# A change to a kernel

A Trainium2 kernel in raw Bass. Each change is traced through the code before it is run; then its result is given, and at the end why.

## The inputs

From the reference program:

~~~python
D_MODEL = 1024
BATCH = 1
SEQ = 2048
DEPTH = 1
CHUNK = 64
Q_BLOCK = 128
D_MIX = D_MODEL
D_ATTN = D_MIX // 2
D_RWKV = D_MIX - D_ATTN
DH_A = 64
DV_A = 2 * DH_A
H_A = D_ATTN // DV_A
ROT_DIM = DH_A // 4
ROPE_THETA = 500000.0
QK_NORM_EPS = 1e-6
SUBLN_EPS = 1e-5
RWKV_HEAD = 64
H_R = D_RWKV // RWKV_HEAD
DECAY_LORA = 64
AAA_LORA = 64
GATE_LORA = 128
LN_X_EPS = 64e-5
RWKV_COLS = 3 * D_RWKV + DECAY_LORA + AAA_LORA + GATE_LORA
D_IN = 3 * D_ATTN + RWKV_COLS
N_GROUPS = 4
EXPERTS_PER_GROUP = 8
N_EXPERTS = N_GROUPS * EXPERTS_PER_GROUP
TOP_K = 2
D_EXPERT = 512
MOE_BLOCK = 128
NORM_EPS = 1e-6
kernel_name = 'hymba_diffattn_rwkv7_hmoe_block'
_drawn_inputs = setup_inputs
def setup_inputs(seed: int = 0) -> dict:
    key = jax.random.key(seed)
    ks = iter(jax.random.split(key, 32))
    f32 = jnp.float32
    L = DEPTH
    nrm = lambda shape, sc: jax.random.normal(next(ks), shape, f32) * sc
    uni = lambda shape, lo, hi: jax.random.uniform(next(ks), shape, f32, lo, hi)
    return {
        'x': nrm((BATCH, SEQ, D_MODEL), 1.0),
        'ln1_g': 1.0 + nrm((L, D_MODEL), 0.02),
        'w_in': nrm((L, D_MODEL, D_IN), D_MODEL ** -0.5),
        'q_norm_g': 1.0 + nrm((L, DH_A), 0.02),
        'k_norm_g': 1.0 + nrm((L, DH_A), 0.02),
        'lambda_q1': nrm((L, DH_A), 0.1),
        'lambda_k1': nrm((L, DH_A), 0.1),
        'lambda_q2': nrm((L, DH_A), 0.1),
        'lambda_k2': nrm((L, DH_A), 0.1),
        'subln_g': 1.0 + nrm((L, DV_A), 0.02),
        'shift_mu': uni((L, RWKV_COLS), 0.0, 1.0),
        'w0': uni((L, D_RWKV), -6.5, -1.5),
        'w_lora_up': nrm((L, DECAY_LORA, D_RWKV), 0.1),
        'a0': nrm((L, D_RWKV), 0.1),
        'a_lora_up': nrm((L, AAA_LORA, D_RWKV), AAA_LORA ** -0.5),
        'g_lora_up': nrm((L, GATE_LORA, D_RWKV), GATE_LORA ** -0.5),
        'k_k': 0.85 + nrm((L, D_RWKV), 0.02),
        'k_a': 1.0 + nrm((L, D_RWKV), 0.02),
        'r_k': nrm((L, D_RWKV), 0.1),
        'ln_x_g': 1.0 + nrm((L, D_RWKV), 0.02),
        'ln_x_b': nrm((L, D_RWKV), 0.02),
        'w_out': nrm((L, D_MIX, D_MODEL), D_MIX ** -0.5),
        'ln2_g': 1.0 + nrm((L, D_MODEL), 0.02),
        'w_router_group': nrm((L, D_MODEL, N_GROUPS), D_MODEL ** -0.5),
        'b_router_group': nrm((L, N_GROUPS), 0.01),
        'w_router_expert': nrm((L, D_MODEL, N_EXPERTS), D_MODEL ** -0.5),
        'b_router_expert': nrm((L, N_EXPERTS), 0.01),
        'w_exp_gate': nrm((L, N_EXPERTS, D_MODEL, D_EXPERT), D_MODEL ** -0.5),
        'w_exp_up': nrm((L, N_EXPERTS, D_MODEL, D_EXPERT), D_MODEL ** -0.5),
        'w_exp_down': nrm((L, N_EXPERTS, D_EXPERT, D_MODEL), D_EXPERT ** -0.5),
    }
def setup_inputs(seed=0):
    import zlib
    import numpy as np
    out = dict(_drawn_inputs(seed))
    spreads = {}
    factors = {'k_norm_g': 8.992,
     'lambda_q1': 64.0,
     'w_lora_up': 2.739,
     'a0': 2.672,
     'k_k': 10.58,
     'k_a': 3.524,
     'ln_x_g': 9.498,
     'ln_x_b': 3.942,
     'b_router_group': 18.569,
     'b_router_expert': 13.527,
     'q_norm_g': 2.687,
     'lambda_k2': 3.045,
     'subln_g': 4.393,
     'ln2_g': 3.472}
    for name, (base, spread) in spreads.items():
        noise = np.random.default_rng([zlib.crc32(name.encode()), seed]).standard_normal(out[name].shape)
        drawn = base * np.exp(spread * noise) if base else spread * noise
        out[name] = __import__('jax').numpy.asarray(drawn.astype(out[name].dtype))
    for name, factor in factors.items():
        out[name] = (out[name] * factor).astype(out[name].dtype)
    return out
~~~

## The kernel

This version passes the check below. Parts that the changes do not touch are left out, as marked.

~~~python
from contextlib import ExitStack
import concourse.bass as bass
from concourse import mybir
import numpy as np
F32 = mybir.dt.float32
I32 = mybir.dt.int32
U32 = mybir.dt.uint32
ACT = mybir.ActivationFunctionType
ALU = mybir.AluOpType
AX = mybir.AxisListType.X
P = 128
D = 1024
S = 2048
KC = D // P
GT = 256
# ... lines 16 to 21 left out
NPAIR = 4
C = 64
NCH = S // C
CPG = GT // C
ROW = 5 * C + 1
N_IN = 3 * DA + RW
NE = 32
# ... lines 29 to 31 left out
NB = 2 * S // BT + 2 * NE
# ... lines 33 to 40 left out
class Pool:
    def __init__(self, nc, ctx, tag):
        self.nc, self.ctx, self.tag = nc, ctx, tag
    def sb(self, name, shape, dt=F32):
        return self.ctx.enter_context(self.nc.sbuf_tensor(f"{self.tag}_{name}", shape, dt))
    def ps(self, name, shape, dt=F32):
        return self.ctx.enter_context(self.nc.psum_tensor(f"{self.tag}_{name}", shape, dt))
    def sem(self, name):
        return self.ctx.enter_context(self.nc.semaphore(f"{self.tag}_{name}"))
class Count:
    def __init__(self, sem, turn, per):
        self.sem, self.turn, self.per, self.n = sem, turn, per, 0
# ... lines 53 to 64 left out
def middle(ap, n):
    return ap.unsqueeze(1).broadcast_to([ap.shape[0], n, ap.shape[1]])
# ... lines 67 to 88 left out
XT = GT // P
def project(nc, io, dr, first_head):
    with ExitStack() as ctx:
# ... lines 92 to 96 left out
        ident = m.sb("ident", [P, P])
# ... lines 98 to 110 left out
        za = m.sb("za", [P, 2, GT])
        cz = m.sb("cz", [P, GT])
        dec = m.sb("dec", [P, 3, GT])
# ... lines 114 to 117 left out
        kmod = m.sb("kmod", [P, GT])
        rk = m.sb("rk", [P, GT])
        bon = m.sb("bon", [P, GT])
        st = m.sb("st", [P, CPG, ROW])
# ... lines 122 to 133 left out
        s_first = m.sem("first")
# ... lines 135 to 142 left out
        s_xs = m.sem("xs")
# ... lines 144 to 160 left out
        s_apart = m.sem("apart")
# ... lines 162 to 165 left out
        s_act = m.sem("act")
        s_dve = m.sem("dve")
        o_st, o_bon, o_g, o_q, o_v = (m.sem(n) for n in ("o_st", "o_bon", "o_g", "o_q", "o_v"))
        block = ctx.enter_context(nc.Block())
# ... lines 170 to 234 left out
        def _(pool):
            with pool.Fori(0, NG) as g:
                pool.wait_ge(s_cs, 16 * g + 16)
                for p in range(8):
                    pool.wait_ge(s_qn, 8 * g + p + 3)
                    pool.wait_ge(s_qo, 8 * g + p + 1)
                    pool.tensor_tensor(m1[:, p % 2, :], qn[:, p % 2, :], cosin[:, 0, :], ALU.mult).then_inc(s_m1, 1)
# ... lines 242 to 304 left out
        def _(act):
# ... lines 306 to 326 left out
            with act.Fori(0, NG) as g:
                ch = Count(s_act, g + 1, XT)
                na = 0
                for j, (kind, i) in enumerate(MAIN):
# ... lines 331 to 354 left out
                    if 5 <= j <= 14 and j % 3 == 2:
# ... lines 356 to 359 left out
                        act.activation(dec[:, 2, :], cz[:, :], ACT.Exp, scale=E_HALF).then_inc(s_dec, 1)
                    for what, p in AUX_A[j]:
                        act.wait_ge(s_aa, NA * g + na + 1)
                        src = aux_a[na % 2][:, 0:GT]
# ... lines 364 to 379 left out
        def _(dve):
# ... lines 381 to 398 left out
            def group(g, half):
                ch = Count(s_dve, g, 2 * RT - 14 + 4 * 7 + 8 * 3)
                def chunked(ap):
                    return ap.rearrange("p (c n) -> p c n", n=C)
                nd = 0
                for j, (kind, i) in enumerate(MAIN):
# ... lines 405 to 408 left out
                    if kind == "mix":
                        u = ubuf[:, j % 2, :]
                        if j < 2:
                            dst = lo[:, j, :]
                        else:
                            dst = krv[:, (j - 2) // 3 % 2, (j - 2) % 3, :]
# ... lines 415 to 428 left out
                    for what, p in AUX_A[j]:
                        ready = NA * g + ORDER_A.index((what, p)) + 3
                        if what == "kk":
# ... lines 432 to 435 left out
                            link(dve, ch, dve.tensor_tensor(kk[:, p % 2, :], kk[:, p % 2, :], kn[:, :], ALU.mult))
                            dve.wait_ge(s_dec, 4 * g + p + 1)
                            dve.wait_ge(o_st, 64 * g + 16 * p + 16)
                            link(dve, ch, dve.tensor_tensor(za[:, 1, :], kk[:, p % 2, :], za[:, 1, :], ALU.mult))
# ... lines 440 to 447 stand in the diff
                            dve.wait_ge(s_aa_free, ready)
                            link(dve, ch, dve.reciprocal(qrr[:, p % 2, :], qrr[:, p % 2, :]))
                            gain = ncol[:, 12 + HEADS[p] // 4:13 + HEADS[p] // 4]
                            dve.scalar_tensor_tensor(qn[:, p % 2, :], qr[:, p % 2, :], gain, qrr[:, p % 2, :],
                                                     ALU.mult, ALU.mult).then_inc(s_qn, 1)
                    for what, p in AUX_D[j]:
                        dve.wait_ge(s_ad, ND * g + nd + 1)
                        src = aux_d[nd % 2][:, 0:GT]
                        nd += 1
                        dve.wait_ge(o_bon, 64 * g + 16 * p + 16)
                        dve.tensor_tensor(bon[:, :], src, krv[:, p % 2, 2, :], ALU.mult).then_inc(s_ad_free, 1)
                    for p in TURNS[j]:
# ... lines 460 to 463 left out
                        dve.sem_inc(s_apart, 1)
# ... lines 465 to 473 left out
                    for what, p in AUX_A[j]:
                        if what == "w":
# ... lines 476 to 482 left out
                            dve.tensor_tensor(za[:, 0, :], cz[:, :], za[:, 0, :], ALU.subtract).then_inc(s_scan, 1)
# ... lines 484 to 530 left out
def attend(nc, io, dr, keep):
    with ExitStack() as ctx:
        m = Pool(nc, ctx, "at")
        qT = [keep["first_head"][:, 0, :], m.sb("qT1", [P, S])]
        kT = [keep["first_head"][:, 1, :], m.sb("kT1", [P, S])]
        vh = [m.sb(f"vh{x}", [P, NT, P]) for x in range(2)]
        ident = m.sb("ident", [P, P])
# ... lines 538 to 553 left out
        s_const = m.sem("const")
# ... lines 555 to 570 left out
        s_dve = m.sem("dve")
        block = ctx.enter_context(nc.Block())
        STEPS = attention_steps()
        def after(eng, sem, n):
# ... lines 575 to 577 left out
        def _(sp):
            def load(h):
                x = h % 2
                after(sp, s_sc, NU_H * (h - 1))
                if h > 0:
                    sp.dma_start(qT[x][:, :], dr["qk"][h]).then_inc(s_ld[x], 16)
                    sp.dma_start(kT[x][:, :], dr["qk"][h + H_A]).then_inc(s_ld[x], 16)
                after(sp, s_pv, NU_H * (h - 1))
                sp.dma_start(vh[x][:, :, :], dr["v"][:, h * P:(h + 1) * P].rearrange("(t p) n -> p t n", p=P))\
                    .then_inc(s_ldv[x], 16)
            for dst, src in ((lams[:, :, :], io["lams"]), (mask[:, :, :], io["c_mask"]), (ident[:, :], io["c_ident"])):
                sp.dma_start(dst, src).then_inc(s_const, 16)
            load(0)
            for h in range(1, H_A):
                load(h)
        @block.tensor
        def _(pe):
# ... lines 595 to 633 left out
        def _(act):
            act.wait_ge(s_lam, 3)
            act.activation(lam[:, 2:4], lam[:, 0:2], ACT.Exp).then_inc(s_lam, 1)
            for kind, u in STEPS:
                if kind == "soft":
                    (t, s), w = UNITS[u], width(u)
                    act.wait_ge(s_mx, u + 1)
                    after(act, s_pd, u + 1 - RE)
                    for c in range(2):
                        ins = act.activation(e[:, u % RE, c, 0:w], sc[u % 2][:, c, 0:w], ACT.Exp,
                                             bias=nmx[:, t % RE, c, s:s + 1], accum_out=sums[:, t % RE, c, s:s + 1])
                    ins.then_inc(s_exp, 1)
                if kind == "maxima":
                    t = u
                    n = t % NT // 4 + 1
                    act.wait_ge(s_df, t + 1)
                    act.activation(f[:, t % RE, :, 0:n], f[:, t % RE, :, 0:n], ACT.Exp).then_inc(s_f, 1)
                if kind == "turn":
                    w = width(u)
                    act.wait_ge(s_tr, u + 1)
                    after(act, s_pv, u - 1)
                    act.activation(pt[:, u % 2, 0:w], ptp[u % 2][:, 0:w], ACT.Copy).then_inc(s_pt, 1)
        @block.gpsimd
        def _(pool):
            for kind, u in STEPS:
                if kind == "scale":
                    (t, s), w = UNITS[u], width(u)
                    pool.wait_ge(s_cf, t + 1)
                    after(pool, s_pd, u - 1)
                    pool.tensor_scalar(tt[:, u % 2, 0:w], e[:, u % RE, 1, 0:w], cf[:, t % RE, 1, s:s + 1], None,
                                       ALU.mult).then_inc(s_t, 1)
        @block.vector
        def _(dve):
            dve.wait_ge(s_const, 48)
            pairs = lams[:, :, :].rearrange("p (a b) n -> p a b n", b=2)
            dve.tensor_tensor(pairs[:, :, 0, :], pairs[:, :, 0, :], pairs[:, :, 1, :], ALU.mult).then_inc(s_lam, 2)
            dve.wait_ge(s_lam, 2)
            dve.tensor_reduce(lam[:, 0:2], pairs[:, :, 0, :], AX, ALU.add).then_inc(s_lam, 1)
# ... lines 672 to 678 left out
            for kind, u in STEPS:
# ... lines 680 to 700 left out
                if kind == "combine":
                    (t, s), w = UNITS[u], width(u)
                    dve.wait_ge(s_t, u + 1)
                    after(dve, s_tr, u - 3)
# ... lines 705 to 707 left out
                if kind == "out":
                    t = u
                    dve.wait_ge(s_pv, last_unit(t) + 1)
# ... lines 711 to 723 stand in the diff
    return {key: n + 1 for n, key in enumerate(order)}
def recur(nc, io, dr, keep, ahead):
    with ExitStack() as ctx:
# ... lines 727 to 751 stand in the diff
        s_const = m.sem("const")
        s_ld = [m.sem(f"ld{n}") for n in range(LOADS)]
        s_pe = m.sem("pe")
# ... lines 755 to 769 stand in the diff
                a, b, c, d = d, a, c, b
# ... lines 771 to 778 stand in the diff
            ahead(sp)
            for c in range(LOADS, NCH):
# ... lines 781 to 929 stand in the diff
        def _(dve):
            def add(name, c, new, src, old):
                dve.wait_ge(s_pe, on_pe[name, c])
                dve.tensor_tensor(new[:, :, :], src, old[:, :, :], ALU.add).then_inc(s_dve, 1)
            def turn(k):
                S_, B_, A_, N_ = k, k + 1, k + 2, k + 3
                ba, bb, bc, bd = banks(k)
                if live(N_):
# ... lines 938 to 951 stand in the diff
                    add("r6", B_, q3, bb[:, :, LO], q2)
                if live(S_):
                    dve.wait_ge(s_dve, on_dve["s3", S_])
                    dve.tensor_tensor(state[1 - S_ % 2][:, :, :], ds_[:, :, :],
# ... lines 956 to 974 stand in the diff
class Early:
    def __init__(self, nc, io, dr, keep, ctx):
        m = Pool(nc, ctx, "me")
        self.dr, self.blank = dr, io["c_blank"]
        self.before = m.sb("before", [P, P])
# ... lines 980 to 987 left out
        self.ident = keep["ident"]
# ... lines 989 to 992 left out
        self.s_const, self.s_wout, self.s_blank = m.sem("const"), m.sem("wout"), m.sem("blank")
# ... lines 994 to 1003 left out
        for n, src in enumerate((self.dr["bonus"], self.dr["g"])):
            sp.dma_start(self.bg[:, T % 2, n], src[:, :, T * GT:(T + 1) * GT].rearrange("a p n -> p a n"))\
                .then_inc(self.s_bg[T % 2], 16)
    def ahead(self, sp):
        sp.dma_start(self.dr["table"].rearrange("(p n) w -> p (n w)", p=P), self.blank).then_inc(self.s_blank, 16)
        for dst, src in self.consts:
            sp.dma_start(dst, src).then_inc(self.s_const, 16)
# ... lines 1011 to 1013 left out
class Weights:
    def __init__(self, nc, io, res, ctx):
        m = Pool(nc, ctx, "ew")
        self.io = io
# ... lines 1018 to 1022 left out
    def gate_up(self, sp, e, x):
        for n, src in enumerate((self.io["w_exp_gate"], self.io["w_exp_up"])):
            sp.dma_start(self.wgu[x][:, :, n, :], src[0, e].rearrange("a (k p) n -> p (a k) n", p=P)).then_inc(self.s_wi[x], 16)
    def down(self, sp, e, x):
        sp.dma_start(self.wd[x], self.io["w_exp_down"][0, e].rearrange("a (k p) n -> p (a k) n", p=P)).then_inc(self.s_wo[x], 16)
def merge(nc, io, dr, keep, early, weights):
    with ExitStack() as ctx:
        m = Pool(nc, ctx, "mg")
        w_out, w_rt, b_rt, cols, subln, ident, mean2, giota, eiota, bg = (
            early.w_out, early.w_rt, early.b_rt, early.cols, early.subln, early.ident, early.mean2, early.giota,
            early.eiota, early.bg)
        s_const, s_wout, s_bg, N_CONST = early.s_const, early.s_wout, early.s_bg, early.n_const
        before, ones, caps, bnum = early.before, early.ones, early.caps, early.bnum
# ... lines 1036 to 1047 left out
        st = m.sb("st", [P, 3, XT])
# ... lines 1049 to 1067 left out
        whole = m.sb("whole", [P, 2, NE], I32)
# ... lines 1069 to 1073 left out
        left = m.sb("left", [P, 2, NE])
# ... lines 1075 to 1095 left out
        s_apart = m.sem("apart")
# ... lines 1097 to 1104 left out
        block = ctx.enter_context(nc.Block())
# ... lines 1106 to 1153 left out
        def _(pool):
            pool.iota(ids[:, :], [[P, NT]], base=0, channel_multiplier=1).then_inc(s_ids, 1)
            pool.wait_ge(s_ids, 1)
            pool.tensor_scalar(rec[:, :, :, 0], wide(ids[:, :], 2), 0.0, None, ALU.add).then_inc(s_tok, 1)
            pool.wait_ge(s_tok, 1)
            pool.wait_ge(early.s_blank, 16)
            for tile in range(NT):
                pool.wait_ge(s_place, tile + 1)
                for n in range(2):
                    pool.indirect_dma_start(dr["table"], bass.IndirectOffsetOnAxis(slot[:, tile, n:n + 1], 0),
                                            rec[:, tile, n, :], None).then_inc(o_sc, 16)
            pool.wait_ge(o_sc, 16 * 2 * NT)
            pool.wait_ge(s_seat, 1)
            seats = dr["table"].rearrange("(n t) w -> n (t w)", t=BT)
            for n in range(2):
                pool.indirect_dma_start(keep["tb"][:, n, :, :].rearrange("p t w -> p (t w)"), None, seats,
                                        bass.IndirectOffsetOnAxis(keep["seat"][:, n:n + 1], 0)).then_inc(keep["s_tb"][n], 16)
# ... lines 1171 to 1471 left out
def experts(nc, io, dr, keep, weights):
    with ExitStack() as ctx:
        m = Pool(nc, ctx, "ex")
        wgu, wd, s_wi, s_wo = weights.wgu, weights.wd, weights.s_wi, weights.s_wo
        ident, cols = keep["ident"], keep["cols"]
# ... lines 1477 to 1481 left out
        rows = m.sb("rows", [P, 2 * P], U32)
# ... lines 1483 to 1497 left out
        py = m.ps("py", [P, 512])
# ... lines 1499 to 1519 left out
        s_apart = m.sem("apart")
        s_apart_pe = m.sem("apart_pe")
        block = ctx.enter_context(nc.Block())
# ... lines 1523 to 1531 left out
        def _(sp):
            def refill(i, q):
                n, first = blocks_of(sp, 4 * i + q - 2)
                sp.wait_ge(s_pgu, first + n)
                weights.gate_up(sp, bass.ds(EPG * q + i, 1), q % 2)
                sp.wait_ge(s_py, first + n)
                weights.down(sp, bass.ds(EPG * q + i, 1), q % 2)
            for q in range(2, 4):
                refill(0, q)
            with sp.Fori(1, EPG) as i:
                for q in range(4):
                    refill(i, q)
# ... lines 1544 to 1604 left out
        def _(pe):
# ... lines 1606 to 1665 left out
            n, first = blocks_of(pe, 2 * i)
            rest(i, 0, n, first)
            turn(i, 0, n, first)
            n, first = blocks_of(pe, 2 * i + 1)
# ... lines 1670 to 1674 left out
        def _(act):
            def silu(b):
                act.wait_ge(s_pgu, b + 1)
                act.activation(sg[:, :], pgu[:, 0, :], ACT.Silu).then_inc(s_sg, 1)
            def copy_h(b):
                act.wait_ge(s_phT, b + 1)
                act.activation(hT[:, :, :], phT[:, 0:2 * P].rearrange("p (a n) -> p a n", n=P), ACT.Copy).then_inc(s_hT, 1)
            for n in range(2):
                act.wait_ge(s_tb[n], 16)
                act.activation(tg[:, n], middle(tb[:, n, :, 1], PARTS), ACT.Copy).then_inc(s_tg, 1)
            for n in range(2):
                act.wait_ge(s_ptg, n + 1)
                act.activation(gates[:, n * P:(n + 1) * P], ptab[:, n, 1, 0:P], ACT.Copy).then_inc(s_gates, 1)
            act.sem_inc(s_hT, 1)
            silu(0)
            more = pairs(act)
            with act.Fori(0, more) as i:
                for n in range(2):
                    b = 2 * i + n
                    copy_h(b)
                    silu(b + 1)
            copy_h(2 * more)
            silu(2 * more + 1)
            copy_h(2 * more + 1)
        @block.vector
        def _(dve):
            gain = cols[:, PC_LN2:PC_LN2 + KC].rearrange("p (h k) -> p k h", h=2)
            def copy_x():
                dve.tensor_tensor(xT[:, :, :].rearrange("p k (h t) -> p k h t", t=BT),
                                  px[:, :, :].rearrange("p k (h t) -> p k h t", t=BT),
                                  gain.unsqueeze(3).broadcast_to([P, 4, 2, BT]), ALU.mult).then_inc(s_xT, 1)
# ... lines 1706 to 1710 left out
            def add(b, x, turn):
                dve.wait_ge(s_py, b + 1)
                dve.wait_ge(s_acc[x], 16 * turn + 16)
                dve.wait_ge(o_y, 16 * b + 16)
                dve.scalar_tensor_tensor(yb[x][:, :], py[:, :], gates[:, bass.ds(b, 1)], acc[x][:, :],
                                         ALU.mult, ALU.add).then_inc(s_yb, 1)
# ... lines 1717 to 1726 left out
            for n in range(2):
                dve.wait_ge(s_pte, n + 1)
                dve.tensor_copy(rows[:, n * P:(n + 1) * P], ptab[:, n, 0, 0:P]).then_inc(s_rows, 1)
# ... lines 1730 to 1753 left out
        keep = {
            "rec": m.sb("rec", [P, NT, 2, 2]),
            "slot": m.sb("slot", [P, NT, 2], U32),
            "seat": m.sb("seat", [P, 2], U32),
            "blocks": m.sb("blocks", [P, 2, NE], I32),
            "turns": m.sb("turns", [P, 1], I32),
            "first_head": m.sb("first_head", [P, 2, S]),
        }
        project(nc, io, dr, keep["first_head"])
        keep["ident"], keep["cols"] = m.sb("ident", [P, P]), m.sb("cols", [P, PC_N])
# ... lines 1764 to 1776 left out
def constants():
# ... lines 1778 to 1787 left out
    ones2 = np.kron(np.eye(2), np.ones((64, 64))).astype(np.float32)
    mask = np.zeros((P, 2, P), np.float32)
    mask[::64, 0, 0:C] = -1e30
    mask[::64, 1, C:] = 1.0
    row, col = np.arange(P)[:, None] % C, np.arange(C)[None, :]
    one = lambda a: a.astype(np.float32)
# ... lines 1794 to 1799 stand in the diff
    reset[:, ::C] = 0.0
    return {"c_ident": np.eye(P, dtype=np.float32), "c_ones2": ones2, "c_cosin": cosin,
            "c_reset": reset, "c_mean2": ones2 / 64,
            "c_giota": np.ascontiguousarray(np.broadcast_to(np.arange(NE, dtype=np.float32) // EPG, (P, NE))),
            "c_eiota": np.ascontiguousarray(np.broadcast_to(np.arange(NE, dtype=np.float32).reshape(NE // EPG, EPG).T.reshape(-1), (P, NE))),
            "c_before": np.triu(np.ones((P, P), np.float32), 1), "c_ones": np.ones((P, P), np.float32),
            "c_caps": np.ascontiguousarray(np.broadcast_to(np.stack(
                [S * np.arange(NE), S // BT * np.arange(NE) - SEATS]).astype(np.float32), (P, 2, NE))),
# ... lines 1808 to 1814 stand in the diff
    def col(name):
        a = np.asarray(inputs[name])[0]
        return a.reshape(-1, P).T
    arrays = {n: np.ascontiguousarray(inputs[n]) for n in
              ("w_in", "w_lora_up", "a_lora_up", "g_lora_up", "w_out", "w_exp_gate", "w_exp_up", "w_exp_down")}
    x = np.asarray(inputs["x"])[0]
    arrays["x"] = np.concatenate([x, np.zeros((2 * GT, D), x.dtype)])
    twice = lambda n: np.concatenate([np.asarray(inputs[n])[0]] * 2).reshape(P, 1)
    arrays["cols"] = np.ascontiguousarray(np.concatenate(
# ... lines 1824 to 1834 left out
    io = {n: nc.dram_tensor(f"in_{n}", a.shape, mybir.dt.from_np(a.dtype), kind="ExternalInput").ap()
          for n, a in arrays.items()}
# ... lines 1837 to 1840 left out
~~~

## The check

Each version is built for the chip and then run in the instruction-level simulator with its race detector on. The run must end, and the outputs must be finite and agree with the reference within bounds. A version can fail by a data race, a semaphore race, a deadlock, NaN or inf, wrong values, a read of memory that it has not written, or a refusal by the build. The simulator fills memory that was never written with NaN and refuses most reads of bytes that still belong to an earlier tile. The race detector takes semaphore waits and drains, with what follows from them, as order. Queue order serves between TensorE's matmuls and transposes, except in the row-tile case below; on another engine it does not order a compute instruction's write after an earlier compute instruction's read, whatever the distance. It also counts as data races, when nothing orders them, two engines on one PSUM bank and 32-partition quadrant, reads included; two matmuls from different row tiles of one tiling mode into one bank and quadrant; and two Pool instructions in which different Q7 cores both read or both write the same 16 partitions, the cores being counted from each operand's start partition. A wait on an engine's compute instruction covers its earlier compute instructions. Most reads of SBUF or PSUM bytes last written under another tensor's name are refused, padding included.

## Change 1, to the kernel above

~~~diff
--- before.py
+++ after.py
@@ -440,8 +440,9 @@
                             dve.scalar_tensor_tensor(st[:, :, 0:C], chunked(kk[:, p % 2, :]), -1.0,
                                                      chunked(dec[:, 1, :]), ALU.mult, ALU.mult)
                             dve.tensor_tensor(st[:, :, C:2 * C], chunked(r), chunked(dec[:, 0, :]), ALU.mult)
-                            dve.tensor_tensor(st[:, :, 2 * C:3 * C], chunked(za[:, 1, :]), chunked(dec[:, 2, :]), ALU.mult)
-                            dve.tensor_tensor(st[:, :, 3 * C:4 * C], chunked(kmod[:, :]), chunked(dec[:, 2, :]), ALU.mult)
+                            for x, left in enumerate((za[:, 1, :], kmod[:, :])):
+                                at = 2 + (x if p < NPAIR // 2 else 1 - x)
+                                dve.tensor_tensor(st[:, :, at * C:(at + 1) * C], chunked(left), chunked(dec[:, 2, :]), ALU.mult)
                             dve.tensor_copy(st[:, :, 4 * C:5 * C], chunked(v))
                             dve.tensor_copy(st[:, :, 5 * C:5 * C + 1], chunked(dec[:, 0, :])[:, :, C - 1:C]).then_inc(s_prep, 1)
                         if what == "norm":
@@ -711,13 +712,12 @@
                     h, i = t // NT, t % NT
                     dve.tensor_copy(keep["o"][:, i, h * P:(h + 1) * P], op[t % 2][:, 0:P]).then_inc(s_o, 1)
             ch.end("attend, VectorE")
-PE_TURN = (("s1", 0), ("gl", 3), ("r1", 2), ("gb", 3), ("s2", 0), ("r5", 1), ("r2q", 2), ("r2p", 2), ("s3", 0), ("r6", 1),
-           ("tok", 2), ("r3q", 2), ("r3l", 2), ("r7", 1), ("y1", 0), ("r4", 2), ("y2", 0), ("r8", 1), ("s0", 1), ("gk", 2))
-ACT_TURN = (("s1", 0), ("r1", 2), ("s2", 0), ("r5", 1), ("r2p", 2), ("tok", 2), ("r3l", 2), ("r7", 1), ("y", 0))
-DVE_TURN = (("gl", 3), ("gb", 3), ("w0", 3), ("r2q", 2), ("s3", 0), ("r6", 1), ("st", 0), ("r3q", 2), ("r4", 2), ("r8", 1),
-            ("gk", 2))
+PE_TURN = (("s1", 0), ("gl", 3), ("r1", 2), ("gbk", 3), ("s2", 0), ("r5", 1), ("r2", 2), ("s3", 0), ("r6", 1), ("tok", 2),
+           ("r3q", 2), ("r3l", 2), ("r7", 1), ("y1", 0), ("r4", 2), ("y2", 0), ("r8", 1), ("s0", 1))
+ACT_TURN = (("s1", 0), ("r1", 2), ("sa", 0), ("r5", 1), ("r2", 2), ("tok", 2), ("r3l", 2), ("r7", 1), ("y", 0))
+DVE_TURN = (("gl", 3), ("gbk", 3), ("sa", 0), ("r2", 2), ("s3", 0), ("r6", 1), ("st", 0), ("r3q", 2), ("r4", 2), ("r8", 1))
 AHEAD = 3
-RINGS = {"gl": 3, "gb": 4, "gk": 2, "tbk": 2, "tv": 3}
+RINGS = {"gl": 3, "g": 4, "tbk": 2, "sv": 3}
 LOADS = 5
 def counts(turn):
     order = [(name, k + ahead) for k in range(-AHEAD, NCH) for name, ahead in turn if 0 <= k + ahead < NCH]
@@ -727,25 +727,22 @@
         m = Pool(nc, ctx, "rw")
         cin = [m.sb(f"cin{n}", [P, NPAIR, ROW]) for n in range(LOADS)]
         eye = m.sb("eye", [P, C])
-        mgb = m.sb("mgb", [P, 2 * C])
-        mgk = m.sb("mgk", [P, 2 * C])
+        mgbk = m.sb("mgbk", [P, 2, 2 * C])
         mgl = m.sb("mgl", [P, 3, C])
+        ident = keep["ident"]
         gl = [m.sb(f"gl{n}", [P, NPAIR, 3, C]) for n in range(RINGS["gl"])]
-        old = keep["first_head"].rearrange("p a (n x y) -> p (a n) x y", x=NPAIR, y=2 * C)
-        gb = [old[:, n] for n in range(4)]
-        gk = [old[:, n] for n in range(4, 6)]
-        tbk = [old[:, n] for n in range(6, 8)]
-        tv = [m.sb(f"tv{n}", [P, NPAIR, C]) for n in range(RINGS["tv"])]
-        w0 = [m.sb(f"w0{n}", [P, NPAIR, C]) for n in range(2)]
+        old = keep["first_head"].rearrange("p a s -> p (a s)").rearrange("p (n r q c) -> p n r q c", n=4, r=2, q=NPAIR)
+        g = [old[:, n] for n in range(RINGS["g"])]
+        tbk = [m.sb(f"tbk{n}", [P, NPAIR, 2 * C]) for n in range(RINGS["tbk"])]
+        sv = [m.sb(f"sv{n}", [P, NPAIR, 2 * C]) for n in range(RINGS["sv"])]
+        w2 = [m.sb(f"w2{n}", [P, NPAIR, 3 * C]) for n in range(2)]
         q5 = [m.sb(f"q5{n}", [P, NPAIR, C]) for n in range(2)]
         state = [m.sb(f"state{n}", [P, NPAIR, C]) for n in range(2)]
-        w2 = m.sb("w2", [P, NPAIR, 2 * C])
-        w4 = m.sb("w4", [P, NPAIR, 2 * C])
+        w4 = m.sb("w4", [P, NPAIR, 2, C])
         l8 = m.sb("l8", [P, NPAIR, C])
         q0, q1, q2, q3 = (m.sb(f"q{n}", [P, NPAIR, C]) for n in range(4))
         ty = [m.sb(f"ty{n}", [P, NPAIR, 2 * C]) for n in range(2)]
         sa0 = m.sb("sa0", [P, NPAIR, C])
-        sa = m.sb("sa", [P, NPAIR, C])
         ds_ = m.sb("ds", [P, NPAIR, C])
         y = keep["y"]
         ps = [m.ps(f"ps{n}", [P, NPAIR, 4 * C]) for n in range(4)]
@@ -755,15 +752,20 @@
         s_act = m.sem("act")
         s_dve = m.sem("dve")
         s_init = m.sem("init")
-        s_apart = m.sem("apart")
+        s_w0 = m.sem("w0_done")
         block = ctx.enter_context(nc.Block())
         on_pe, on_act, on_dve = counts(PE_TURN), counts(ACT_TURN), counts(DVE_TURN)
         HALVES = [slice(0, C), slice(C, P)]
         LO, HI, PAIR = slice(0, C), slice(C, 2 * C), slice(0, 2 * C)
+        W0, PAIR2 = slice(2 * C, 3 * C), slice(2 * C, 4 * C)
         def live(c):
             return 0 <= c < NCH
-        def token_half(p, r):
-            return HALVES[r] if p < NPAIR // 2 else HALVES[1 - r]
+        def first(p):
+            return p % 2 == 0
+        def whole(couple):
+            return couple.rearrange("p a n -> p (a n)").rearrange("p (r q n) -> p r q n", r=2, q=NPAIR)
+        def split(ap):
+            return ap.rearrange("p (r q) n -> p r q n", r=2)
         def banks(k):
             a, b, c, d = 0, 1, 2, 3
             for _ in range(k + AHEAD):
@@ -771,8 +773,7 @@
             return ps[a], ps[b], ps[c], ps[d]
         @block.sync
         def _(sp):
-            for dst, src in ((eye[:, :], io["c_eye"]), (mgb[:, :], io["c_mgb"]), (mgk[:, :], io["c_mgk"]),
-                             (mgl[:, :, :], io["c_mgl"])):
+            for dst, src in ((eye[:, :], io["c_eye"]), (mgbk[:, :, :], io["c_mgbk"]), (mgl[:, :, :], io["c_mgl"])):
                 sp.dma_start(dst, src).then_inc(s_const, 16)
             for c in range(LOADS):
                 sp.dma_start(cin[c][:, :, :], dr["chunks"][c]).then_inc(s_ld[c], 16)
@@ -781,149 +782,191 @@
                 sp.wait_ge(s_pe, on_pe["y1", c - LOADS])
                 sp.wait_ge(s_dve, on_dve["st", c - LOADS])
                 sp.dma_start(cin[c % LOADS][:, :, :], dr["chunks"][c]).then_inc(s_ld[c % LOADS], 16)
+        @block.gpsimd
+        def _(pool):
+            for c in range(NCH):
+                pool.wait_ge(s_dve, on_dve["gbk", c])
+                for h in range(2):
+                    rows = HALVES[h]
+                    ins = pool.tensor_tensor(split(w2[c % 2][rows, :, W0]), g[c % RINGS["g"]][rows, :, 2 * h:2 * h + 2, LO],
+                                             eye[rows, :].unsqueeze(1).unsqueeze(1).broadcast_to([C, 2, 2, C]), ALU.add)
+                ins.then_inc(s_w0, 1)
         @block.tensor
         def _(pe):
-            A, R, B, K, V = (slice(n * C, (n + 1) * C) for n in range(5))
-            AR = slice(0, 2 * C)
+            A, R, V = slice(0, C), slice(C, 2 * C), slice(4 * C, 5 * C)
+            AR, BK = slice(0, 2 * C), slice(2 * C, 4 * C)
             def product(out, lhs, rhs, start=True, stop=True):
                 return pe.matmul(out, lhs, rhs, start=start, stop=stop)
-            def every(*products):
-                for j in range(NPAIR // 2):
-                    for f in products:
-                        for p in (j, j + NPAIR // 2):
-                            for r in range(2):
-                                ins = f(p, HALVES[r], token_half(p, r))
-                ins.then_inc(s_pe, 1)
-            def first(p):
-                return p % (NPAIR // 2) == 0
+            def heads():
+                for q in range(2):
+                    for p in (q, q + 2):
+                        for r in range(2):
+                            yield p, r, HALVES[r], HALVES[p // 2], HALVES[1 - p // 2], 2 * r + p % 2
+            def features(r):
+                return slice(r * C, (r + 1) * C)
+            def b_of(p):
+                return slice(2 * C, 3 * C) if p < 2 else slice(3 * C, 4 * C)
             def turn(k):
                 S_, B_, A_, N_ = k, k + 1, k + 2, k + 3
                 ba, bb, bc, bd = banks(k)
                 xs, xa, xn = cin[S_ % LOADS], cin[A_ % LOADS], cin[N_ % LOADS]
+                ga, gn, gs = (g[c % RINGS["g"]] for c in (A_, N_, S_))
                 if live(S_):
                     if S_ > 0:
                         pe.wait_ge(s_dve, on_dve["st", S_ - 1])
                     pe.wait_ge(s_pe, on_pe["s0", S_])
-                    every(lambda p, r, t: product(ba[t, p, LO], xs[r, p, A], state[S_ % 2][r, p, :], False, not first(p)))
+                    for p, r, f, t, u, j in heads():
+                        ins = product(ba[t, j, LO], xs[f, p, A], state[S_ % 2][f, p, :], False, not first(p))
+                    ins.then_inc(s_pe, 1)
                 if live(N_):
                     pe.wait_ge(s_ld[N_ % LOADS], 16 * (N_ // LOADS) + 16)
                     if live(k):
                         pe.wait_ge(s_dve, on_dve["r8", k])
-                    every(lambda p, r, t: product(bb[t, p, LO], xn[r, p, A], xn[r, p, B]))
+                    for p, r, f, t, u, j in heads():
+                        ins = product(bb[t, j, LO], xn[f, p, A], xn[f, p, b_of(p)])
+                    ins.then_inc(s_pe, 1)
                 if live(A_):
-                    pe.wait_ge(s_dve, on_dve["w0", A_])
+                    pe.wait_ge(s_dve, on_dve["gbk", A_])
                     if live(k - 1):
                         pe.wait_ge(s_act, on_act["y", k - 1])
                     elif live(k + 1):
                         pe.wait_ge(s_act, on_act["tok", k + 1])
-                    g, u = gl[A_ % RINGS["gl"]], gb[A_ % RINGS["gb"]]
-                    every(lambda p, r, t: product(bc[t, p, LO], g[t, p, 0, :], u[t, p, LO]),
-                          lambda p, r, t: product(bc[t, p, HI], u[t, p, LO], g[t, p, 0, :]))
+                    l = gl[A_ % RINGS["gl"]]
+                    for p, r, f, t, u, j in heads():
+                        product(bc[t, j, HI], l[t, j, 0, :], ga[t, r, p, LO])
+                        ins = product(bc[t, j, LO], ga[t, r, p, LO], l[t, j, 0, :])
+                    ins.then_inc(s_pe, 1)
                 if live(N_):
-                    if live(k + 1):
-                        pe.wait_ge(s_dve, on_dve["gk", k + 1])
-                    every(lambda p, r, t: product(bd[t, p, PAIR], xn[r, p, B], xn[r, p, AR]))
+                    for p, r, f, t, u, j in heads():
+                        ins = product(whole(bd)[:, r, p, :], xn[f, p, BK], xn[f, p, AR])
+                    ins.then_inc(s_pe, 1)
                 if live(S_):
                     pe.wait_ge(s_dve, on_dve["r8", S_])
                     pe.wait_ge(s_act, on_act["s1", S_])
-                    every(lambda p, r, t: product(ba[t, p, LO], q5[S_ % 2][t, p, :], sa0[t, p, :]))
+                    for p, r, f, t, u, j in heads():
+                        ins = product(ba[t, j, LO], q5[S_ % 2][t, j, :], sa0[t, j, :])
+                    ins.then_inc(s_pe, 1)
                 if live(B_):
                     pe.wait_ge(s_dve, on_dve["r4", B_])
                     if live(N_):
                         pe.wait_ge(s_dve, on_dve["gl", N_])
-                    g1 = gl[B_ % RINGS["gl"]]
-                    every(lambda p, r, t: product(bb[r, p, LO], q2[t, p, :], eye[t, :]),
-                          lambda p, r, t: product(bb[r, p, HI], g1[t, p, 1, :], q2[t, p, :]))
+                    l = gl[B_ % RINGS["gl"]]
+                    for p, r, f, t, u, j in heads():
+                        product(bb[f, p, LO], q2[t, j, :], eye[t, :])
+                        ins = product(bb[f, p, HI], l[t, j, 1, :], q2[t, j, :])
+                    ins.then_inc(s_pe, 1)
                 if live(A_):
                     pe.wait_ge(s_act, on_act["r1", A_])
-                    every(lambda p, r, t: product(bc[t, p, LO], w2[t, p, HI], w0[A_ % 2][t, p, :]))
+                    pe.wait_ge(s_w0, A_ + 1)
                     if live(N_):
-                        pe.wait_ge(s_dve, on_dve["gb", N_])
-                    elif live(B_):
-                        pe.wait_ge(s_dve, on_dve["gk", B_])
-                    every(lambda p, r, t: product(bd[t, p, LO], w2[t, p, HI], w2[t, p, LO]),
-                          lambda p, r, t: product(bd[t, p, HI], w2[t, p, LO], w2[t, p, HI]))
+                        pe.wait_ge(s_dve, on_dve["gbk", N_])
+                    w = w2[A_ % 2]
+                    for p, r, f, t, u, j in heads():
+                        product(bd[t, j, 0:2 * C], w[t, j, 0:C], w[t, j, C:3 * C])
+                        ins = product(bd[t, j, 2 * C:3 * C], w[t, j, C:2 * C], w[t, j, 0:C])
+                    ins.then_inc(s_pe, 1)
                 if live(S_):
-                    pe.wait_ge(s_act, on_act["s2", S_])
-                    tb_, v_ = tbk[S_ % RINGS["tbk"]], tv[S_ % RINGS["tv"]]
-                    every(lambda p, r, t: product(ba[r, p, LO], tb_[t, p, LO], sa[t, p, :], True, False),
-                          lambda p, r, t: product(ba[r, p, LO], tb_[t, p, HI], v_[t, p, :], False, True))
+                    pe.wait_ge(s_act, on_act["sa", S_])
+                    pe.wait_ge(s_dve, on_dve["sa", S_])
+                    for p, r, f, t, u, j in heads():
+                        ins = product(ba[f, p, LO], tbk[S_ % RINGS["tbk"]][:, p, features(r)], sv[S_ % RINGS["sv"]][:, p, features(r)])
+                    ins.then_inc(s_pe, 1)
                 if live(B_):
                     pe.wait_ge(s_act, on_act["r5", B_])
-                    every(lambda p, r, t: product(bb[t, p, LO], ty[0][r, p, LO], ty[0][r, p, HI]))
+                    for p, r, f, t, u, j in heads():
+                        ins = product(bb[t, j, LO], ty[0][f, p, LO], ty[0][f, p, HI])
+                    ins.then_inc(s_pe, 1)
                 if live(A_):
-                    pe.wait_ge(s_dve, on_dve["r2q", A_])
-                    every(lambda p, r, t: product(bc[t, p, 0:C], xa[r, p, B], eye[r, :]),
-                          lambda p, r, t: product(bc[t, p, C:2 * C], xa[r, p, K], eye[r, :]),
-                          lambda p, r, t: product(bc[t, p, 2 * C:3 * C], xa[r, p, V], eye[r, :]))
-                    pe.wait_ge(s_act, on_act["r2p", A_])
-                    every(lambda p, r, t: product(bd[t, p, LO], w4[t, p, HI], q0[t, p, :]))
+                    for p in (0, 2, 1, 3):
+                        product(bc[HALVES[1 - p // 2], p, PAIR2], xa[:, p, V], ident[:, :])
+                    for p in range(NPAIR):
+                        ins = product(bc[:, p, PAIR], xa[:, p, BK], ident[:, :])
+                    ins.then_inc(s_pe, 1)
+                    pe.wait_ge(s_dve, on_dve["r2", A_])
+                    pe.wait_ge(s_act, on_act["r2", A_])
+                    for p, r, f, t, u, j in heads():
+                        ins = product(bd[t, j, LO], w4[t, j, 1, :], q0[t, j, :])
+                    ins.then_inc(s_pe, 1)
                     if live(S_):
                         pe.wait_ge(s_dve, on_dve["s3", S_])
-                    every(lambda p, r, t: product(ba[t, p, LO], w4[t, p, LO], w4[t, p, HI]))
+                    for p, r, f, t, u, j in heads():
+                        ins = product(ba[t, j, LO], w4[t, j, 0, :], w4[t, j, 1, :])
+                    ins.then_inc(s_pe, 1)
                 if live(B_):
                     pe.wait_ge(s_dve, on_dve["r6", B_])
-                    g2 = gl[B_ % RINGS["gl"]]
-                    every(lambda p, r, t: product(bb[r, p, LO], q3[t, p, :], eye[t, :]),
-                          lambda p, r, t: product(bb[r, p, HI], g2[t, p, 2, :], q3[t, p, :]))
+                    l = gl[B_ % RINGS["gl"]]
+                    for p, r, f, t, u, j in heads():
+                        product(bb[f, p, LO], q3[t, j, :], eye[t, :])
+                        ins = product(bb[f, p, HI], l[t, j, 2, :], q3[t, j, :])
+                    ins.then_inc(s_pe, 1)
                 if live(S_):
                     if live(A_):
                         pe.wait_ge(s_act, on_act["tok", A_])
                     elif live(k - 1):
                         pe.wait_ge(s_act, on_act["y", k - 1])
-                    every(lambda p, r, t: product(bc[r, p, LO], state[S_ % 2][r, p, :], xs[r, p, R], first(p), False))
+                    for p, r, f, t, u, j in heads():
+                        ins = product(bc[f, p, LO], state[S_ % 2][f, p, :], xs[f, p, R], first(p), False)
+                    ins.then_inc(s_pe, 1)
                 if live(A_):
                     pe.wait_ge(s_dve, on_dve["r3q", A_])
                     pe.wait_ge(s_act, on_act["r3l", A_])
-                    every(lambda p, r, t: product(bd[t, p, LO], l8[t, p, :], q1[t, p, :]))
+                    for p, r, f, t, u, j in heads():
+                        ins = product(bd[t, j, LO], l8[t, j, :], q1[t, j, :])
+                    ins.then_inc(s_pe, 1)
                 if live(S_):
                     pe.wait_ge(s_pe, on_pe["y1", S_])
-                    v_, k_, u_ = tv[S_ % RINGS["tv"]], gk[S_ % RINGS["gk"]], gb[S_ % RINGS["gb"]]
-                    every(lambda p, r, t: product(bc[r, p, LO], v_[t, p, :], k_[t, p, HI], False, False),
-                          lambda p, r, t: product(bc[r, p, LO], sa[t, p, :], u_[t, p, HI], False, not first(p)))
+                    for p, r, f, t, u, j in heads():
+                        ins = product(bc[f, p, LO], sv[S_ % RINGS["sv"]][:, p, features(r)], gs[:, r, p, HI], False, not first(p))
+                    ins.then_inc(s_pe, 1)
                 if live(B_):
                     pe.wait_ge(s_act, on_act["r7", B_])
                     if not live(A_) and live(S_):
                         pe.wait_ge(s_dve, on_dve["s3", S_])
-                    every(lambda p, r, t: product(ba[t, p, LO], ty[1][r, p, LO], ty[1][r, p, HI]))
-                    pe.wait_ge(s_dve, on_dve["gk", B_])
+                    for p, r, f, t, u, j in heads():
+                        ins = product(ba[t, j, LO], ty[1][f, p, LO], ty[1][f, p, HI])
+                    ins.then_inc(s_pe, 1)
                     pe.wait_ge(s_act, on_act["tok", B_])
                     if live(A_):
                         pe.wait_ge(s_dve, on_dve["r4", A_])
-                    k0, v0 = gk[B_ % RINGS["gk"]], tv[B_ % RINGS["tv"]]
-                    every(lambda p, r, t: product(bd[t, p, LO], k0[t, p, LO], v0[t, p, :], first(p), False))
-                if live(A_):
-                    every(lambda p, r, t: product(bb[t, p, PAIR], xa[r, p, K], xa[r, p, AR]))
-            pe.wait_ge(s_const, 64)
+                    for p, r, f, t, u, j in heads():
+                        ins = product(bd[t, j, LO], g[B_ % RINGS["g"]][u, r, p, LO], sv[B_ % RINGS["sv"]][u, p, features(r)],
+                                      first(p), False)
+                    ins.then_inc(s_pe, 1)
+            pe.wait_ge(s_const, 48)
             pe.wait_ge(s_init, 1)
             for k in range(-AHEAD, NCH):
                 turn(k)
         @block.scalar
         def _(act):
-            def copy(name, c, *pairs):
-                act.wait_ge(s_pe, on_pe["y2" if name == "y" else name, c])
+            def copy(name, c, *pairs, after=None):
+                act.wait_ge(s_pe, on_pe[after or name, c])
                 for dst, src in pairs:
                     ins = act.activation(dst, src, ACT.Copy)
                 ins.then_inc(s_act, 1)
             def turn(k):
                 S_, B_, A_ = k, k + 1, k + 2
                 ba, bb, bc, bd = banks(k)
+                top, low = HALVES
                 if live(S_):
                     copy("s1", S_, (sa0[:, :, :], ba[:, :, LO]))
                 if live(A_):
-                    copy("r1", A_, (w2[:, :, :], bc[:, :, PAIR]))
+                    copy("r1", A_, (w2[A_ % 2][:, :, PAIR], bc[:, :, PAIR]))
                 if live(S_):
-                    copy("s2", S_, (sa[:, :, :], ba[:, :, LO]))
+                    copy("sa", S_, (sv[S_ % RINGS["sv"]][top, 0:2, :].rearrange("p q (r n) -> p r q n", r=2),
+                                    split(ba[top, :, LO])), after="s2")
                 if live(B_):
                     copy("r5", B_, (ty[0][:, :, :], bb[:, :, PAIR]))
                 if live(A_):
-                    copy("r2p", A_, (w4[:, :, :], bd[:, :, PAIR]))
-                    copy("tok", A_, (tbk[A_ % RINGS["tbk"]][:, :, :], bc[:, :, PAIR]), (tv[A_ % RINGS["tv"]][:, :, :], bc[:, :, 2 * C:3 * C]))
+                    act.wait_ge(s_dve, on_dve["r2", A_])
+                    copy("r2", A_, (w4[:, :, :, :], bd.rearrange("p a (x y n) -> p a x y n", x=2, y=2)[:, :, :, 0, :]))
+                    v = sv[A_ % RINGS["sv"]]
+                    copy("tok", A_, (v[low, 0:2, :], bc[low, 0:2, PAIR2]), (v[top, 2:4, :], bc[top, 2:4, PAIR2]),
+                         (tbk[A_ % RINGS["tbk"]][:, :, :], bc[:, :, PAIR]))
                     copy("r3l", A_, (l8[:, :, :], ba[:, :, LO]))
                 if live(B_):
                     copy("r7", B_, (ty[1][:, :, :], bb[:, :, PAIR]))
                 if live(S_):
-                    copy("y", S_, (y[:, :, S_ * C:(S_ + 1) * C], bc[:, :, LO]))
+                    copy("y", S_, (y[:, :, S_ * C:(S_ + 1) * C], bc[:, :, LO]), after="y2")
             for k in range(-AHEAD, NCH):
                 turn(k)
         @block.vector
@@ -938,14 +981,20 @@
                     dve.wait_ge(s_pe, on_pe["gl", N_])
                     dve.tensor_tensor(gl[N_ % RINGS["gl"]][:, :, :, :], bb[:, :, LO].unsqueeze(2).broadcast_to([P, NPAIR, 3, C]),
                                       mgl[:, :, :].unsqueeze(1).broadcast_to([P, NPAIR, 3, C]), ALU.mult).then_inc(s_dve, 1)
-                    dve.wait_ge(s_pe, on_pe["gb", N_])
-                    dve.tensor_tensor(gb[N_ % RINGS["gb"]][:, :, :], bd[:, :, PAIR], middle(mgb[:, :], NPAIR), ALU.mult)\
-                        .then_inc(s_dve, 1)
-                    dve.wait_ge(s_dve, on_dve["gb", N_])
-                    dve.tensor_tensor(w0[N_ % 2][:, :, :], gb[N_ % RINGS["gb"]][:, :, LO], middle(eye[:, :], NPAIR), ALU.add)\
-                        .then_inc(s_dve, 1)
+                    dve.wait_ge(s_pe, on_pe["gbk", N_])
+                    for r in range(2):
+                        ins = dve.tensor_tensor(g[N_ % RINGS["g"]][:, r].rearrange("p (h q) n -> p h q n", h=2),
+                                                whole(bd)[:, r].rearrange("p (h q) n -> p h q n", h=2),
+                                                mgbk[:, :, :].unsqueeze(2).broadcast_to([P, 2, 2, 2 * C]), ALU.mult)
+                    ins.then_inc(s_dve, 1)
+                if live(S_):
+                    low = HALVES[1]
+                    dve.wait_ge(s_pe, on_pe["s2", S_])
+                    dve.tensor_copy(sv[S_ % RINGS["sv"]][low, 2:4, :].rearrange("p q (r n) -> p r q n", r=2),
+                                    split(ba[low, :, LO])).then_inc(s_dve, 1)
                 if live(A_):
-                    add("r2q", A_, q0, bc[:, :, LO], w0[A_ % 2])
+                    dve.wait_ge(s_pe, on_pe["r2", A_])
+                    dve.tensor_tensor(q0[:, :, :], bd[:, :, HI], w2[A_ % 2][:, :, W0], ALU.add).then_inc(s_dve, 1)
                 if live(S_):
                     add("s3", S_, ds_, ba[:, :, LO], state[S_ % 2])
                 if live(B_):
@@ -956,19 +1005,15 @@
                                       cin[S_ % LOADS][:, :, 5 * C:5 * C + 1].broadcast_to([P, NPAIR, C]), ALU.mult)\
                         .then_inc(s_dve, 1)
                 if live(A_):
-                    dve.wait_ge(s_dve, on_dve["r2q", A_])
+                    dve.wait_ge(s_dve, on_dve["r2", A_])
                     add("r3q", A_, q1, bd[:, :, LO], q0)
                     dve.wait_ge(s_dve, on_dve["r3q", A_])
                     add("r4", A_, q2, bd[:, :, LO], q1)
                 if live(B_):
                     dve.wait_ge(s_dve, on_dve["r6", B_])
                     add("r8", B_, q5[B_ % 2], ba[:, :, LO], q3)
-                if live(A_):
-                    dve.wait_ge(s_pe, on_pe["gk", A_])
-                    dve.tensor_tensor(gk[A_ % RINGS["gk"]][:, :, :], bb[:, :, PAIR], middle(mgk[:, :], NPAIR), ALU.mult)\
-                        .then_inc(s_dve, 1)
             dve.memset(state[0][:, :, :], 0.0).then_inc(s_init, 1)
-            dve.wait_ge(s_const, 64)
+            dve.wait_ge(s_const, 48)
             for k in range(-AHEAD, NCH):
                 turn(k)
 NEG = -1e30
@@ -1794,6 +1839,7 @@
     past = one(row <= col)
     mgb = np.concatenate([one((row < col) & (row // 16 == col // 16)), past], 1)
     mgk = np.concatenate([one(row < col), past], 1)
+    mgbk = np.concatenate([np.stack([mgb, mgk], 1)[:C], np.stack([mgk, mgb], 1)[C:]])
     mgl = np.stack([one((col < row) & (row // 16 == col // 16)),
                     one((row // 32 == col // 32) & (row // 16 > col // 16)), one(row // 32 > col // 32)], 1)
     reset = np.ones((P, GT), np.float32)
@@ -1808,7 +1854,7 @@
             "c_bnum": np.arange(P)[:, None].astype(np.float32) + np.array([[0, P]], np.float32),
             "c_blank": np.tile(np.array([S, 0], np.float32), TABLE).reshape(P, -1),
              "c_mask": mask,
-            "c_eye": one(row == col), "c_mgb": mgb, "c_mgk": mgk, "c_mgl": mgl}
+            "c_eye": one(row == col), "c_mgbk": np.ascontiguousarray(mgbk), "c_mgl": mgl}
 def kernel(**inputs):
     import concourse.bacc as _bacc
     from concourse.bass_utils import run_bass_kernel_spmd as _run
~~~

### Trace

1. The diff, hunk by hunk.
- project: the B and K columns of `st` swap for `p >= 2`.
- Turn tables: "gb" and "gk" become "gbk"; "r2q" and "r2p" become "r2"; "sa" is new on ACT and DVE; the rings are `g` 4, `tbk` 2, `sv` 3.
- Allocation: `mgbk`, `g` over `first_head`, `tbk`, `sv` [P,4,128], two `w2` [P,4,192], `w4` [P,4,2,64], `ident`; `s_w0` replaces `s_apart`.
- Helpers `first`, `whole`, `split`; three constant loads instead of four.
- A new GpSimd block writes `w2[..., W0]`.
- PE: `heads()` replaces `every`; gbk, r2, s3, tok and y2 are reshaped.
- ACT: the copies r1, sa, r2 and tok change.
- DVE: gbk, sa, r2; "w0" and "gk" go; the `s_const` waits become 48.
- constants: `mgbk`.

2. Counts. PE increments once each, in the order s1, gl, r1, gbk, s2, r5, r2, s3, r6, tok, r3q, r3l, r7, y1, r4, y2, r8, s0: 18, as in `PE_TURN`. ACT has nine copies in `ACT_TURN` order. DVE gives gl, gbk, sa, r2, s3, r6, st, r3q, r4, r8, and each `live` test matches its offset. Three loads of 16 give 48. Pool increments once per chunk, and r2 waits `A_ + 1`. No count disagrees.

3. Geometry. Each `ps` tile is [P,4,256] fp32, 4 KiB, so two banks. Indices 0 and 1 lie in bank 0, indices 2 and 3 in bank 1. `heads()` yields (p,r,t,j): (0,0,top,0), (0,1,top,2), (2,0,low,0), (2,1,low,2), (1,0,top,1), (1,1,top,3), (3,0,low,1), (3,1,low,3). Since j = 2r + p%2, an output `[t, j]` is in bank r, and `[f, p]` is in bank p//2. `whole(bd)[:, r]` spans elements 512r to 512r+511, which is bank r. The rotation gives new ba = old bd, new bb = old ba, bc fixed, new bd = old bb.

4. Do two row tiles meet in one bank and quadrant within a group? The Trainium skill, PSUM — Partial Sum Buffer, states that different row tiles must not write one bank together.
- Rows f into `[t, j]` (s1, gl, r6, r8): bank r takes only rows of half r. The same holds for gbk.
- Rows t into `[f, p]` (r5, r7): bank p//2 takes only rows of half p//2.
- Rows t into `[t, j]` (r1, s2, r2, r3q, r3l, r4) and rows f into `[f, p]` (y1): the quadrant is fixed by the row half.
- s0 uses rows u into `[t, j]`: one row half per quadrant.
- s3, y2 and tok use all 128 rows.
Inside each group there is no pair.

5. Between groups. s0 (rows u) is followed by s1 (rows f) in the same tile; `pe.wait_ge(s_pe, on_pe["s0", S_])` orders them. gbk and gl differ in tiling and bank. tok lost `on_dve["r2q"]`. Its bc writes follow r1's, and r2's wait `on_act["r1", A_]` shows that r1 has completed and has been copied out. s0 after r4 waits `on_dve["r4", A_]`. At k=30, s0(31) follows r2(31) of turn 29, and DVE r8(30), awaited at s2, is later than r4(31).

6. gbk lost its wait on "gk". Its bd is the earlier bb, last read by ACT r7(k) and DVE r6(k). PE r8(k) waited `on_act["r7", B_]`, PE r7(k) waited `on_dve["r6", B_]`, and gl waits DVE r8(k). At k=-3 the tile is fresh. At k=-2 it held gl(0), read by DVE gl(0); r1(0) waits DVE gbk(0), which comes later. At k=-1 it held gl(1), and r1(1) waits DVE gbk(1). The missing wait is covered on every trip.

7. Two engines on one bank and quadrant.
- sa: ACT reads `ba[top]`, quadrants 0–1; DVE reads `ba[low]`, quadrants 2–3. s3 waits both before writing ba.
- r2: ACT waits `on_dve["r2", A_]` before reading bd, and r3q waits both engines.
- DVE s3 waits PE s3, which waited ACT sa.
- ACT r3l waits PE r3l, which waited DVE s3.
- r2 at k=29 (A=31, N dead): bd was last read by ACT r7(29), ordered through PE r8(29), DVE r8(29) and the wait in s2.

8. The Pool block. Each instruction uses one half for `w2`, `g` and `eye`, so all three operands start at the same partition. Counted from the start partition, core 0 takes partitions 0–15 in h=0 and 64–79 in h=1. Across chunks the same half meets the same core numbers, so different cores never share 16 partitions. All operands are SBUF with three free dims. The increment on h=1 covers h=0.
- `w2[c%2]` W0 was last read by PE r2(c-2) and DVE r2(c-2) in turn c-4. DVE gbk(c) waited PE gbk(c), which follows PE r1(c-1) and its predecessors, and DVE gbk(c) is later than DVE r2(c-2). A wait on it covers both.
- DVE r2 reads W0 after PE r2, which waited `s_w0`.
- The indices match: top `g[top, r, 0:2]` and low `g[low, r, 2:4]` map to j = 2r + q.

9. Ring reuse.
- `g` slot c%4 is rewritten in turn c-3. y2(c-4) read it in turn c-4, before PE gbk(c). Pool(c-4) is ordered through `s_w0` at r2(c-4).
- `sv` slot c%3: tok(c) in turn c-2 follows y2(c-3) on PE.
- `tbk` slot: tok(c) follows s3(c-2) in the same turn.
- DVE writes `ds_`, `q0` and `q5` sit behind PE waits that themselves waited on the earlier DVE reads: s1 on st, s2 on r8.

10. First reads. DVE gbk writes both r of every `g` slot in full, under the name `first_head`. `sv` gets sa in top 0:2 and low 2:4, and V in low 0:2 and top 2:4; s0 reads only the V quarters (`u`). s3 and y2 read everything after both sa waits. `w4[:, :, 0]` is columns 0:64 and `w4[:, :, 1]` is columns 128:192, both written by r2. ACT reads only the PAIR2 quarters that tok wrote. The load of `keep["ident"]` relative to `recur` lies in lines left out; `ahead(sp)` loads `self.consts` on another semaphore, and whether ident is among them is not printed.

11. Values. For p<2, BK is [B,K], so B is in the top half, which is t; for p≥2 B is low, which is t again. `mgbk[top]` = [mgb, mgk] and `mgbk[low]` = [mgk, mgb] agree with h = p//2. The r1 outputs swap sides: LO is the old HI, and HI is the old LO. r2 gives columns 0:64 = oldHIᵀ·oldLO, 64:128 = oldHIᵀ·W0, and 128:192 = oldLOᵀ·oldHI, which are the old r2p and r2q. s3 contracts Bᵀ with sa and Kᵀ with V; y2 likewise. s0 takes K rows of `g` with V.

12. Accumulation flags. In s0, bank r, top quadrants: p=0 starts and clears, then p=1 finds clear bits and overwrites; low quadrants take p=2, then p=3. s1 adds. In y1, bank 0 takes p=0 then p=1 and bank 1 takes p=2 then p=3, per half f. y2 adds where y1 set the bits.

13. Weighing. No printed line gives a certain fault. The open point is the unprinted load of `ident`, first read by tok at k=-2. The riskiest new access is Pool's write of `w2[..., W0]`, closed by `pool.wait_ge(s_dve, on_dve["gbk", c])` and `pe.wait_ge(s_w0, A_ + 1)`. The forecast is a pass.

Verdict before the run: it passes the check (chance of passing: 66 in 100).

### Result

The version failed with a data race.

~~~text
RaceCondition: Single-core race (core 0)
READ(keep_ident) without proper synchronization with prior op WRITE(keep_ident) that updates me_const to 80, but this READ only waited on me_const >= 0. The prior op is SDMA packets on HWDGE queue of SP (qSPDynamicHW) engines 0,1,2,3,4,5,6,7,8,9,10,11,12,13,14,15 (#230 on engine 0).
Prior Instruction I-8681 :  SP DMACopy out=[dt.float32@keep_ident_set:[[128, 128], [1, 128]]] in=[dt.float32@in_c_ident_set:[[128, 128], [1, 128]]] queue=qSPDynamicHW mode=Copy oob_is_err=True cce_op=AluOpType.bypass single_packet=False ant_dge_precooked=True  update:S[me_const]+=16
Current Instruction I-8947 :  PE Matmult out=[dt.float32@rw_ps2_set+65664:[[1024, 64], [1, 128]]] in=[dt.float32@keep_ident_set:[[128, 128], [1, 128]], dt.float32@rw_cin0_set+256:[[1284, 128], [1, 64]]] start_tensor_calc=True stop_tensor_calc=True tile_size=(128, 64) tile_position=(0, 64) 
~~~

## Trying a fix

Steps 10 and 13 left this point open. The prior line is SP's load of `c_ident` into `keep_ident`, bringing `me_const` to 80. The current line is a PE matmul into `rw_ps2` columns 128 to 191: the V product of "tok" for A_ = 0, whose moving operand `ident[:, :]` the change introduced. Before it PE waits for the chunk load, `rw_const` and compute semaphores, never `me_const`; 48 on the `recur` semaphore covers only eye, mgbk and mgl. PE must wait for the load. A wait for 80 alone would be unsafe if further loads follow, since their increments are ordered neither after it nor after those counted. The wait therefore takes the whole of `Early.consts`. A second identity tile would need more SBUF. The two "tok" loops are the only printed readers of `ident` in `recur`.

~~~diff
--- before.py
+++ after.py
@@ -878,4 +878,6 @@
                     ins.then_inc(s_pe, 1)
                 if live(A_):
+                    if A_ == 0:
+                        pe.wait_ge(keep["early"].s_const, 16 * len(keep["early"].consts))
                     for p in (0, 2, 1, 3):
                         product(bc[HALVES[1 - p // 2], p, PAIR2], xa[:, p, V], ident[:, :])
@@ -1032,4 +1034,5 @@
         self.subln = m.sb("subln", [P, P])
         self.ident = keep["ident"]
+        keep["early"] = self
         self.mean2 = m.sb("mean2", [P, P])
         self.giota = m.sb("giota", [P, NE])
~~~

The full count orders every constant load, `ident` included, before the first "tok", and PE keeps that order in later turns. SP issues these loads in `ahead(sp)` with no printed wait on PE before them, so no circular wait appears. The count rests on `consts` likely being a list and `ahead` the only place that raises `s_const`; the left-out lines could differ. A later fault may also have been hidden. Chance of passing: 77 in 100.

The patched version passed the check.

The run confirms that the wait covers the load of `ident` and bears out the guess that `16 * len(...consts)`, over a list left out, can be reached; it was not run on a chip. The patch cures the fault. The first "tok" also waits for constants that it does not read. The cause's "columns 128 to 191" is false: `PAIR2` with a 128-column `ident` gives columns 128 to 255.

## Why change 1 failed

The rule comes from the Trainium skill, DMA: Bandwidth & Descriptors: only the full semaphore increment of a DMA means that all its data has landed, and completion is not FIFO per issuing engine. A chip can therefore multiply by stale bytes; how often is not run.

Before the change `recur` used `eye`, loaded on its own `s_const`, and never read `keep["ident"]`.

The trace in hindsight. Step 10 reached the place and left it open: "`ahead(sp)` loads `self.consts` on another semaphore, and whether ident is among them is not printed." Step 13 called it "The open point", then forecast a pass, which holds only if that load is ordered before the first read.

The list `self.consts` is left out, but the printed lines pointed to a fault. `Early` holds `self.ident = keep["ident"]` beside `m.sem("const")` under the tag "me", `merge` pairs `early.ident` with `early.s_const`, `attend` loads its own `ident`, and no wait in the failing `recur` names a semaphore of `Early`. A race should have been ranked first. The patched version adds that missing wait.

Step 5 names a true order that does not bear on this tile at "At k=30, s0(31) follows r2(31) of turn 29". By the rotation, bd at k=30 is bb of turn 29, last read by ACT r7(30) and DVE r6(30). The waits `on_act["r7", B_]` and `on_dve["r6", B_]` for chunk 31 cover both, so no fault follows. Step 9 slips on `q5`: DVE never reads it. Its reader is PE s2, and DVE's wait on the later PE r8 covers that read.

To carry over. When a phase starts reading a tensor that another object owns and loads by DMA, find a wait on that DMA's own semaphore, at its full count, ahead of the first read, made by the reader or by an engine on which the reader in turn waits. A semaphore with the same local name, or a wait on an earlier DMA from the same queue, does not cover it.
